# A change to a kernel

A Trainium2 kernel in raw Bass for eight cores. Each change is traced through the code before it is run; then its result is given, and at the end why.

## The inputs

From the reference program:

~~~python
D_MODEL = 1024
BATCH = 8
SEQ = 2048
DEPTH = 2
DEC_BATCH = 128
DEC_SEQ = 4
PAST_LEN = 16384
N_MIXERS = 2
N_RET_LAYERS = (DEPTH + 1) // 2
N_REC_LAYERS = DEPTH // 2
RET_HEADS = 4
RET_DK = D_MODEL // RET_HEADS
RET_DV = 2 * D_MODEL // RET_HEADS
RET_QK = RET_HEADS * RET_DK
RET_VDIM = RET_HEADS * RET_DV
RET_CHUNK = 128
ROPE_BASE = 10000.0
D_RNN = 1280
LRU_BLOCKS = 8
LRU_BS = D_RNN // LRU_BLOCKS
CONV_W = 4
LRU_C = 8.0
D_FF = 2816
ALPHA = (2.0 * DEPTH) ** 0.25
BETA = (8.0 * DEPTH) ** -0.25
LN_EPS = 1e-5
GN_EPS = 1e-6
def setup_inputs(seed: int = 0) -> dict:
    key = jax.random.key(seed)
    ks = jax.random.split(key, 32)
    f32 = jnp.float32
    nrm = lambda k, shape, s: jax.random.normal(k, shape, f32) * s
    u = jax.random.uniform(ks[24], (N_REC_LAYERS, D_RNN), f32, 0.9, 0.999)
    a0 = u ** (1.0 / LRU_C)
    return {
        'x_prompt': nrm(ks[0], (BATCH, SEQ, D_MODEL), 1.0),
        'x_sample': nrm(ks[1], (DEC_BATCH, DEC_SEQ, D_MODEL), 1.0),
        'state_ret': nrm(ks[2], (N_RET_LAYERS, DEC_BATCH, RET_HEADS, RET_DK, RET_DV), 0.5),
        'state_conv': nrm(ks[3], (N_REC_LAYERS, DEC_BATCH, CONV_W - 1, D_RNN), 1.0),
        'state_lru': nrm(ks[4], (N_REC_LAYERS, DEC_BATCH, D_RNN), 0.5),
        'ln_g': 1.0 + nrm(ks[5], (DEPTH, 3, D_MODEL), 0.02),
        'ln_b': nrm(ks[6], (DEPTH, 3, D_MODEL), 0.02),
        'ffn1_w_in': nrm(ks[7], (DEPTH, D_MODEL, 2 * D_FF), D_MODEL ** -0.5),
        'ffn1_w_out': nrm(ks[8], (DEPTH, D_FF, D_MODEL), BETA * D_FF ** -0.5),
        'ffn2_w_in': nrm(ks[9], (DEPTH, D_MODEL, 2 * D_FF), D_MODEL ** -0.5),
        'ffn2_w_out': nrm(ks[10], (DEPTH, D_FF, D_MODEL), BETA * D_FF ** -0.5),
        'ret_w_in': nrm(ks[11], (N_RET_LAYERS, D_MODEL, 2 * RET_QK + 2 * RET_VDIM), D_MODEL ** -0.5),
        'ret_gn_g': 1.0 + nrm(ks[12], (N_RET_LAYERS, RET_VDIM), 0.02),
        'ret_w_out': nrm(ks[13], (N_RET_LAYERS, RET_VDIM, D_MODEL), BETA * RET_VDIM ** -0.5),
        'rec_w_in': nrm(ks[14], (N_REC_LAYERS, D_MODEL, 2 * D_RNN), D_MODEL ** -0.5),
        'rec_conv_w': nrm(ks[15], (N_REC_LAYERS, CONV_W, D_RNN), CONV_W ** -0.5),
        'rec_conv_b': nrm(ks[16], (N_REC_LAYERS, D_RNN), 0.02),
        'rec_w_a': nrm(ks[17], (N_REC_LAYERS, LRU_BLOCKS, LRU_BS, LRU_BS), LRU_BS ** -0.5),
        'rec_b_a': nrm(ks[18], (N_REC_LAYERS, D_RNN), 0.02),
        'rec_w_i': nrm(ks[19], (N_REC_LAYERS, LRU_BLOCKS, LRU_BS, LRU_BS), LRU_BS ** -0.5),
        'rec_b_i': nrm(ks[20], (N_REC_LAYERS, D_RNN), 0.02),
        'rec_lam': jnp.log(a0) - jnp.log1p(-a0),
        'rec_w_out': nrm(ks[21], (N_REC_LAYERS, D_RNN, D_MODEL), BETA * D_RNN ** -0.5),
    }
~~~

## The kernel

This version passes the check below. Parts that the changes do not touch are left out, as marked.

~~~python
import math
from collections import deque
from contextlib import ExitStack
import numpy as np
import concourse.bass as bass
import concourse.mybir as mybir
from concourse.bass_utils import run_bass_kernel_spmd
F32 = mybir.dt.float32
BF16 = mybir.dt.bfloat16
AF = mybir.ActivationFunctionType
ALU = mybir.AluOpType
NCORES = 8
# ... lines 13 to 16 left out
DEC_T = 4
NSAMP = DEC_B // NCORES
NG = 2
PG = SEQ // NG
SG = NSAMP // NG
SCOL = SG * DEC_T
T = PG + SCOL
CN = 512
# ... lines 25 to 28 left out
RC = 10
# ... lines 30 to 46 left out
REG_C = 26880
# ... lines 48 to 52 left out
class Buf:
    __slots__ = ("name", "w", "r", "dsem", "wt", "rt", "we")
    def __init__(self, name):
        self.name = name
        self.w = None
        self.r = {}
        self.dsem = None
        self.wt = 0.0
        self.rt = 0.0
        self.we = None
class FW:
# ... lines 64 to 127 left out
    def dma(self, eng, out, in_, buf, write, is_output=False):
# ... lines 129 to 132 left out
        if buf.dsem is None:
            if buf.name not in self.named:
                self.named[buf.name] = self.new_dsem(buf.name)
            buf.dsem = self.named[buf.name]
        d = buf.dsem
# ... lines 138 to 140 left out
        if write:
            buf.w = tok
            buf.r = {}
        else:
            buf.r["dma" + str(id(d))] = tok
# ... lines 146 to 150 left out
    def replay(self, block):
# ... lines 152 to 159 left out
        @block.sync
        def _(e):
            run("sync", e)
        @block.scalar
        def _(e):
            run("act", e)
        @block.vector
        def _(e):
            run("dve", e)
        @block.gpsimd
        def _(e):
            run("pool", e)
        @block.tensor
# ... lines 173 to 177 left out
        self.on = False
class Pool:
    def __init__(self, name, items):
        self.name = name
        self.free = list(items)
    def put(self, it):
        self.free.append(it)
# ... lines 185 to 188 left out
class Dma:
    __slots__ = ("eng", "out", "in_", "buf", "write", "kb", "is_output")
    def __init__(self, eng, out, in_, buf, write, kb, is_output=False):
        self.eng, self.out, self.in_, self.buf, self.write, self.kb, self.is_output = eng, out, in_, buf, write, kb, is_output
# ... lines 193 to 205 left out
class Sched:
# ... lines 207 to 213 left out
    def spawn(self, gen, prio):
        s = Strand(gen, prio, self.seq)
        self.seq += 1
        self.strands.append(s)
        self.advance(s, None)
# ... lines 219 to 224 left out
    def start(self, r):
# ... lines 226 to 242 left out
        b = r.buf
        return max(t, (max(b.wt, b.rt) if r.write else b.wt) + HOP)
    def emit(self, r, t):
# ... lines 246 to 261 left out
        fw.dma(r.eng, r.out, r.in_, r.buf, r.write, r.is_output)
# ... lines 263 to 266 left out
        if r.write:
            r.buf.wt = done
            r.buf.we = "dma"
            r.buf.rt = 0.0
        else:
            r.buf.rt = max(r.buf.rt, done)
    def run(self):
        while self.strands:
            moved = True
            while moved:
                moved = False
                for s in sorted(self.strands, key=lambda s: (s.prio() if callable(s.prio) else s.prio, s.seq)):
                    r = s.req
                    if isinstance(r, Pool):
# ... lines 281 to 307 left out
            if best is None:
                if self.strands:
                    raise RuntimeError("stuck: " + "; ".join(f"{s.gen.__name__}:{s.req.name if isinstance(s.req, Pool) else s.req}" for s in self.strands))
# ... lines 311 to 314 left out
class Region:
# ... lines 316 to 340 left out
    def buf(self, name, dsem=None):
        b = Buf(name)
        b.r = dict(self.legacy)
        b.rt = self.lt
        b.dsem = dsem
        self.bufs.append(b)
        return b
    def alloc(self, shape_free, dtype):
        esz = 4 if dtype == F32 else 2
        n = int(np.prod(shape_free))
        nb = (n * esz + 31) // 32 * 32
        assert self.off + nb <= self.nbytes, f"region overflow {self.off}+{nb}>{self.nbytes}"
        a = self.ap[:, self.off // 4:(self.off + nb) // 4]
        self.off += nb
        if dtype != F32:
            a = a.bitcast(dtype)
        a = a[:, 0:n]
        if len(shape_free) == 2:
            a = a.rearrange("p (a b) -> p a b", a=shape_free[0])
        elif len(shape_free) == 3:
            a = a.rearrange("p (a b c) -> p a b c", a=shape_free[0], b=shape_free[1])
        return a
# ... lines 363 to 369 left out
CT_LAY, CT_W = _layout([("tri", 512), ("ksc", 16), ("kdec", 16), ("geps", 16), ("triS", 32), ("kscS", 4), ("kdecS", 4),
                        ("gepsS", 4), ("colmask", SG * 32), ("rowmask", SG), ("lneps", 1), ("quarter", 1), ("one", 1),
# ... lines 372 to 375 left out
def build_ctab():
    c = np.zeros((128, CT_W), np.float64)
    def put(name, a, rows=128):
        o, w = CT_LAY[name]
        c[0:rows, o:o + w] = a
# ... lines 381 to 394 left out
    bb, tt = m32 // 4, m32 % 4
    put("triS", ((tt[None, :] >= tt[:, None]) & (bb[None, :] == bb[:, None])).astype(np.float64), rows=32)
    put("kscS", np.stack([np.exp(-LGAM[h] * (tt + 1.0)) / 16.0 for h in range(HEADS)], 1), rows=32)
    put("kdecS", np.stack([np.exp(LGAM[h] * (3.0 - tt)) / 16.0 for h in range(HEADS)], 1), rows=32)
    put("gepsS", np.stack([GN_EPS * np.exp(-2.0 * LGAM[h] * (tt + 1.0)) for h in range(HEADS)], 1), rows=32)
    o, _ = CT_LAY["colmask"]
    for b in range(SG):
        c[:, o + b * 32:o + (b + 1) * 32] = (bb == b).astype(np.float64)[None, :]
    put("rowmask", (bb[:, None] == np.arange(SG)[None, :]).astype(np.float64), rows=32)
# ... lines 404 to 411 left out
def build_rot():
# ... lines 413 to 415 left out
    for g in range(NG):
        pos = np.concatenate([np.arange(g * PG, (g + 1) * PG), np.tile(PAST + np.arange(DEC_T), SG)]).astype(np.float32)
# ... lines 418 to 421 left out
def rec_gate_kcs():
    res = []
    for fo in range(5):
        lo, hi = fo * 128, fo * 128 + 127
# ... lines 426 to 430 left out
GATE_TILES = [(fo, kc) for fo in range(5) for kc in GATE_KCS[fo]]
REC_PAIRS = [(0, 1), (2, 3), (4,), (5, 6), (7, 8), (9,)]
def item_list():
    items = []
    def ffn(nm, l):
        items.extend((f"{nm}in{l}", j, 2048) for j in range(FJ))
        items.extend((f"{nm}out{l}", j, 2048) for j in range(11))
    ffn("f1", 0)
    for h in range(HEADS):
        items.extend(("ret", h * 8 + j, 2048) for j in range(8))
    ffn("f2", 0)
# ... lines 442 to 449 stand in the diff
ITEMS = item_list()
def fm(v, nchunk):
    return np.ascontiguousarray(v.reshape(nchunk, 128).T)
def tiles_of(W, nk, noc):
    t = W.reshape(nk, 128, noc, 128).transpose(2, 0, 1, 3).reshape(noc * nk, 128, 128)
    return t.reshape(-1, 16, 128, 128).transpose(0, 2, 1, 3).reshape(-1, 128, 2048)
def kc_cols(W):
    return W.reshape(KC, 128, W.shape[1]).transpose(1, 0, 2).reshape(128, KC * W.shape[1])
def prep_shared(inp):
    f = lambda a: np.ascontiguousarray(np.asarray(a, dtype=np.float32))
# ... lines 460 to 478 left out
    for nm, base in (("recg", 0), ("recx", D_RNN)):
        out = np.zeros((6, 128, 2048), np.float32)
        for k, pr in enumerate(REC_PAIRS):
            for n, F in enumerate(pr):
                out[k, :, n * 1024:(n + 1) * 1024] = kc_cols(W[:, base + F * 128:base + (F + 1) * 128])
        src[nm] = out
    out = np.zeros((4, 128, 2048), np.float32)
    for a, key in enumerate(("rec_w_a", "rec_w_i")):
        Wb = f(inp[key][0])
        for hf in range(2):
            dense = np.zeros((640, 640), np.float32)
            for nl in range(4):
                dense[nl * 160:(nl + 1) * 160, nl * 160:(nl + 1) * 160] = Wb[hf * 4 + nl]
            for n, (fo, kc) in enumerate(GATE_TILES):
                out[hf * 2 + a, :, n * 128:(n + 1) * 128] = dense[kc * 128:(kc + 1) * 128, fo * 128:(fo + 1) * 128]
    src["recgate"] = out
    src["recout"] = tiles_of(f(inp["rec_w_out"][0]), RC, 8)
    sh["wts"] = np.stack([src[nm][k] for nm, k, _ in ITEMS])
    pt = np.zeros((128, PT_W), np.float32)
    def put(name, a):
        o, w = PT_LAY[name]
        pt[:, o:o + w] = a
# ... lines 501 to 503 left out
    cw = f(inp["rec_conv_w"][0])
    put("conv_w", np.concatenate([fm(cw[j], RC) for j in range(4)], 1))
    put("conv_b", fm(f(inp["rec_conv_b"][0]), RC))
    put("b_a", fm(f(inp["rec_b_a"][0]), RC))
    put("b_i", fm(f(inp["rec_b_i"][0]), RC))
    put("lam", fm(f(inp["rec_lam"][0]), RC))
# ... lines 510 to 513 left out
def prep_core(inp, c):
    f = lambda a: np.asarray(a, dtype=np.float32)
    xp = f(inp["x_prompt"][c])
    xs = f(inp["x_sample"][c * NSAMP:(c + 1) * NSAMP]).reshape(NSAMP * DEC_T, D)
    xall = np.concatenate([xp, xs], axis=0)
    d = {"xT": np.ascontiguousarray(xall.reshape(SEQ + NSAMP * DEC_T, KC, 128).transpose(2, 1, 0))}
    d["sret"] = np.ascontiguousarray(f(inp["state_ret"][0, c * NSAMP:(c + 1) * NSAMP]))
    sc = f(inp["state_conv"][0, c * NSAMP:(c + 1) * NSAMP])
    d["sconvT"] = np.ascontiguousarray(sc.reshape(NG, SG, 3, RC, 128).transpose(0, 4, 3, 1, 2))
    sl = f(inp["state_lru"][0, c * NSAMP:(c + 1) * NSAMP])
    d["slruT"] = np.ascontiguousarray(sl.reshape(NG, SG, RC, 128).transpose(0, 3, 2, 1))
    return d
def build_program():
    nc = bass.Bass("TRN2", target_bir_lowering=False)
    NTOK = SEQ + NSAMP * DEC_T
    def din(name, shape):
        return nc.dram_tensor(name, list(shape), F32, kind="ExternalInput").ap()
    def dout(name, shape):
        return nc.dram_tensor(name, list(shape), F32, kind="ExternalOutput").ap()
    xT_d = din("xT", [128, KC, NTOK])
    sret_d = din("sret", [NSAMP, HEADS, DK, DV])
    sconv_d = din("sconvT", [NG, 128, RC, SG, 3])
    slru_d = din("slruT", [NG, 128, RC, SG])
# ... lines 537 to 543 left out
    convp_d = dout("convT_p", [128, RC, 3])
    convs_d = dout("convT_s", [NG, 128, RC, SG, 3])
    lrup_d = dout("lruT_p", [128, RC])
    lrus_d = dout("lruT_s", [NG, 128, RC, SG])
    st = ExitStack()
    with st:
        fw = FW(nc, st)
        sc = Sched(fw)
        def sb(name, shape, dt):
            return st.enter_context(nc.sbuf_tensor("s_" + name, list(shape), dt))
        xa_t = sb("xa", [128, KC, T], F32)
        xb_t = sb("xb", [128, KC, T], BF16)
        ring_t = [sb(f"wb{i}", [128, 2048], BF16) for i in range(RING)]
        s32_t = sb("s32", [128, HEADS, 2, DV], F32)
        ctab_t = sb("ctab", [128, CT_W], F32)
        ptab_t = sb("ptab", [128, PT_W], F32)
        pder_t = sb("pder", [128, 96 + 40], F32)
        ident_t = sb("ident", [128, 128], BF16)
        ones_t = sb("ones", [128, 128], BF16)
# ... lines 563 to 568 stand in the diff
        zqS_t = sb("zqS", [128, KC, SCOL], BF16)
        lnS_t = sb("lnS", [128, 2, SCOL], F32)
        tS_t = sb("tS", [128, KC, SCOL], F32)
        regA_t = sb("regA", [128, REG_A // 4], F32)
        regB_t = sb("regB", [128, REG_B // 4], F32)
        regC_t = sb("regC", [128, REG_C // 4], F32)
        ps_t = [st.enter_context(nc.psum_tensor(f"ps{i}", [128, 512], F32)) for i in range(8)]
        regs = [Region(regA_t[:], REG_A), Region(regB_t[:], REG_B)]
        regC = Region(regC_t[:], REG_C)
        PS = Pool("ps", [(ps_t[i], Buf(f"ps{i}")) for i in range(8)])
        FP = Pool("fp", [(fp_t[i], Buf(f"fp{i}")) for i in range(NFP)])
        ZQ = Pool("zq", [(zq_t[i], Buf(f"zq{i}")) for i in range(NZQ)])
        SA = Pool("sa", [(sa_t[i], Buf(f"sa{i}")) for i in range(4)])
        xa_b = [[Buf(f"xa{c}_{k}") for k in range(KC)] for c in range(2)] + [Buf("xaS")]
        xb_b = [[Buf(f"xb{c}_{k}") for k in range(KC)] for c in range(2)] + [Buf("xbS")]
        ring_b = [Buf(f"wb{i}") for i in range(RING)]
        s32_b = [[Buf(f"s32_{h}_{f}") for f in range(2)] for h in range(HEADS)]
        ctab_b, ptab_b, pder_b = Buf("ctab"), Buf("ptab"), Buf("pder")
        ident_b, ones_b, onesf_b = Buf("ident"), Buf("ones"), Buf("onesf")
        hc_b = [Buf(f"hc{i}") for i in range(RC)]
        cc_b = [Buf(f"cc{i}") for i in range(RC)]
        zqS_b, lnS_b, tS_b = Buf("zqS"), Buf("lnS"), Buf("tS")
# ... lines 591 to 623 left out
        def act(out, in_, func, reads, writes, bias=None, scale=None):
            def fn(e):
                kw = {}
                if bias is not None:
                    kw["bias"] = bias
                if scale is not None:
                    kw["scale"] = scale
                return e.activation(out=out, in_=in_, func=func, **kw)
            return Op("act", fn, tuple(reads), tuple(writes), 0.2 + width(out) * 0.00085 + (0.1 if scale is not None else 0), TAB.get(func))
        def tt(eng, out, a, b, op, reads, writes):
            n = width(out)
            cost = 0.15 + n * 0.00105 if eng == "dve" else 0.2 + n * 0.0022
            return Op(eng, lambda e: e.tensor_tensor(out=out, in0=a, in1=b, op=op), tuple(reads), tuple(writes), cost)
        def stt(eng, out, a, s, b, op0, op1, reads, writes):
            n = width(out)
            cost = 0.15 + n * 0.00105 if eng == "dve" else 0.2 + n * 0.0022
            return Op(eng, lambda e: e.scalar_tensor_tensor(out=out, in0=a, scalar=s, in1=b, op0=op0, op1=op1),
                      tuple(reads), tuple(writes), cost)
        def ts(eng, out, a, s1, s2, op0, op1, reads, writes):
            n = width(out)
            cost = 0.1 + n * 0.0009 if eng == "dve" else 0.2 + n * 0.0012
            def fn(e):
                if op1 is None:
                    return e.tensor_scalar(out=out, in0=a, scalar1=s1, scalar2=None, op0=op0)
                return e.tensor_scalar(out=out, in0=a, scalar1=s1, scalar2=s2, op0=op0, op1=op1)
            return Op(eng, fn, tuple(reads), tuple(writes), cost)
        def cp(eng, out, a, reads, writes):
            n = width(out)
            cost = 0.1 + n * 0.0009 if eng == "dve" else 0.15 + n * 0.0009
            return Op(eng, lambda e: e.tensor_copy(out=out, in_=a), tuple(reads), tuple(writes), cost)
        def mset(eng, out, val, writes):
            return Op(eng, lambda e: e.memset(out, val), (), tuple(writes), 0.1 + width(out) * 0.0005)
        MUL, ADD, SUB = ALU.mult, ALU.add, ALU.subtract
        def init():
            yield Dma("sync", ptab_t[:], ptab_d[:, :], ptab_b, True, 100)
            yield Dma("sync", ctab_t[:], ctab_d[:, :], ctab_b, True, 500)
            yield mset("dve", ones_t[:], 1.0 / D, (ones_b,))
            yield mset("dve", onesf_t[:], 1.0 / D, (onesf_b,))
            for h in range(HEADS):
                for f in range(2):
                    yield mset("pool", s32_t[:, h, f, :], 0.0, (s32_b[h][f],))
            for i in range(RC):
                yield mset("pool", hc_t[:, i:i + 1], 0.0, (hc_b[i],))
                yield mset("pool", cc_t[:, i, :], 0.0, (cc_b[i],))
            yield ts("dve", pder_t[:, 0:96], ptab_t[:, 0:96], ALPHA, None, MUL, None, (ptab_b,), (pder_b,))
            yield cp("dve", ident_t[:], CT("ident"), (ctab_b,), (ident_b,))
            yield act(PD(96, 106), PT("lam", 0, 10), AF.Exp, (ptab_b,), (pder_b,), scale=-1.0)
            yield act(PD(96, 106), PD(96, 106), AF.Ln, (pder_b, ctab_b), (pder_b,), bias=CT("one"), scale=1.0)
            yield ts("dve", PD(96, 106), PD(96, 106), -0.5 * LRU_C, None, MUL, None, (pder_b,), (pder_b,))
            yield ts("dve", PD(106, 116), PT("b_a", 0, 10), 0.5, None, MUL, None, (ptab_b,), (pder_b,))
            yield ts("dve", PD(116, 126), PT("b_i", 0, 10), 0.5, None, MUL, None, (ptab_b,), (pder_b,))
# ... lines 675 to 708 left out
        def xcols(g, ci):
            return g * PG + ci * CN if ci < 2 else SEQ + g * SCOL
        def loadx(th, g, kc, exb, exa):
# ... lines 712 to 715 left out
            if kc % 2:
                yield cp("pool", xb_t[:, kc, c0:c0 + CN], xs, (xa_b[ci][kc],), (xb_b[ci][kc],))
            else:
                yield act(xb_t[:, kc, c0:c0 + CN], xs, AF.Copy, (xa_b[ci][kc],), (xb_b[ci][kc],))
            exb[kc].on = True
            yield ts("dve", xs, xs, ALPHA, None, MUL, None, (xa_b[ci][kc],), (xa_b[ci][kc],))
            exa[kc].on = True
        def loadxS(g, exb, exa):
            xs = xa_t[:, :, PG:T]
            o = xcols(g, 2)
            yield Dma("sync", xs, xT_d[:, :, o:o + SCOL], xa_b[2], True, 128)
            yield act(xb_t[:, :, PG:T], xs, AF.Copy, (xa_b[2],), (xb_b[2],))
            exb.on = True
            yield ts("dve", xs, xs, ALPHA, None, MUL, None, (xa_b[2],), (xa_b[2],))
            exa.on = True
        def evac(th, oc, it, half, zc, xaev):
# ... lines 732 to 736 left out
            if half:
                yield stt("dve", xs, po[:, :], 0.5, xs, MUL, ADD, (pob, b), (b,))
            else:
                yield tt("dve", xs, po[:, :], xs, ADD, (pob, b), (b,))
            PS.put(it)
            zc[oc] += 1
        def evacS(it, half, zcS, xaev):
# ... lines 744 to 746 left out
            pv = po[:, 0:KC * SCOL].rearrange("p (k n) -> p k n", k=KC)
            if half:
                yield stt("dve", xs, pv, 0.5, xs, MUL, ADD, (pob, xa_b[2]), (xa_b[2],))
            else:
                yield tt("dve", xs, pv, xs, ADD, (pob, xa_b[2]), (xa_b[2],))
            PS.put(it)
            zcS[0] += 1
        def out_pass(th, nk, src, srcS, half, zc, zcS):
            t = 0
            itS = None
            while t < 8 * nk:
                w, wb = yield from getw(th)
                tt_ = 0
                while tt_ < 16 and t < 8 * nk:
# ... lines 761 to 772 left out
                    if th.samp:
# ... lines 774 to 780 left out
                        yield mm(itS[0][:, oc * SCOL:(oc + 1) * SCOL], itS[1], [(wts[i], ss[i][0]) for i in range(m)],
                                 [wb] + [s[1] for s in ss], start=(k == 0), stop=(k + m == nk))
                    if k + m == nk:
                        sc.spawn(evac(th, oc, it, half, zc, th.xa), -1)
# ... lines 785 to 787 left out
            if th.samp:
                sc.spawn(evacS(itS, half, zcS, th.xaS), -1)
        def ln_tail(th, kc, idx, final, g, y, exb, exa):
# ... lines 791 to 794 left out
            if not final:
                yield act(xb_t[:, kc, c0:c0 + CN], z, AF.Identity, (zb, ptab_b), (xb_b[ci][kc],), bias=lb, scale=lg)
                exb[kc].on = True
                def keep():
                    yield ts("dve", z, z, PD(idx * 8 + kc), PD(48 + idx * 8 + kc), MUL, ADD, (zb, pder_b), (zb,))
                    exa[kc].on = True
                sc.spawn(keep(), 3)
                return
            yt, yb = y
            yield act(yt[:, kc, :], yt[:, kc, :], AF.Identity, (yb[kc], ptab_b), (yb[kc],), bias=lb, scale=lg)
            o = xcols(g, ci)
            yield Dma("sync", yT_d[:, kc, o:o + CN], yt[:, kc, :], yb[kc], False, 256, True)
            if g + 1 < NG:
                yield from loadx(th, g + 1, kc, exb, exa)
        def ln(th, idx, final, g, zc, need, exb, exa):
# ... lines 810 to 814 left out
            fb = fp[1]
            zs = [xa_t[:, oc, c0:c0 + CN] for oc in range(KC)]
            zb = xa_b[ci]
            for oc in range(KC):
# ... lines 819 to 823 left out
                if oc == 1:
                    yield tt("pool", S, zs[0], zs[1], ADD, (zb[0], zb[1]), (fb,))
                elif 1 < oc < KC - 1:
                    yield tt("pool", S, S, zs[oc], ADD, (fb, zb[oc]), (fb,))
            p = yield PS
            yield mm(p[0][:, :], p[1], [(onesf_t[:], S), (onesf_t[:], zs[KC - 1])], (onesf_b, fb, zb[KC - 1]))
            yield act(vv, p[0][:, :], AF.Square, (p[1],), (fb,))
            yield tt("dve", vv, q[0][:, :], vv, SUB, (q[1], fb), (fb,))
            PS.put(q)
            yield act(vv, vv, AF.Ln, (fb, ctab_b), (fb,), bias=CT("lneps"), scale=1.0)
            yield act(vv, vv, AF.Exp, (fb,), (fb,), scale=-0.5)
            yield stt("dve", S, p[0][:, :], -1.0, vv, MUL, MUL, (p[1], fb), (fb,))
            PS.put(p)
            y = None
            if final:
                r = regs[ci]
                r.reset()
                y = (r.alloc([KC, CN], F32), [r.buf(f"y{ci}_{k}") for k in range(KC)])
                if th.samp:
                    th.yS = (r.alloc([KC, SCOL], F32), r.buf("yS"))
            left = [KC]
            def apply(kc):
                yield tt("dve", zs[kc], zs[kc], vv, MUL, (zb[kc], fb), (zb[kc],))
                if final:
                    yield tt("dve", y[0][:, kc, :], zs[kc], S, ADD, (zb[kc], fb), (y[1][kc],))
                else:
                    yield tt("dve", zs[kc], zs[kc], S, ADD, (zb[kc], fb), (zb[kc],))
# ... lines 851 to 853 left out
                yield from ln_tail(th, kc, idx, final, g, y, exb, exa)
            for kc in range(KC):
                sc.spawn(apply(kc), -0.9 + 0.05 * kc)
        def lnS(th, idx, final, g, zcS, need, exb, exa):
# ... lines 858 to 861 left out
            p, pb = it
            yield mm(p[:, 0:SCOL], pb, [(onesf_t[:], xa_t[:, kc, PG:T]) for kc in range(KC)], (onesf_b, zb))
            yield act(zqS_t[:], z, AF.Square, (zb,), (zqS_b,))
            yield mm(p[:, SCOL:2 * SCOL], pb, [(ones_t[:], zqS_t[:, kc, :]) for kc in range(KC)], (ones_b, zqS_b))
            r, nm = lnS_t[:, 0, :], lnS_t[:, 1, :]
            yield act(r, p[:, 0:SCOL], AF.Square, (pb,), (lnS_b,))
            yield tt("dve", r, p[:, SCOL:2 * SCOL], r, SUB, (pb, lnS_b), (lnS_b,))
            yield act(r, r, AF.Ln, (lnS_b, ctab_b), (lnS_b,), bias=CT("lneps"), scale=1.0)
            yield act(r, r, AF.Exp, (lnS_b,), (lnS_b,), scale=-0.5)
            yield stt("dve", nm, p[:, 0:SCOL], -1.0, r, MUL, MUL, (pb, lnS_b), (lnS_b,))
            PS.put(it)
            sh = [128, KC, SCOL]
            yield tt("dve", z, z, r.unsqueeze(1).broadcast_to(sh), MUL, (zb, lnS_b), (zb,))
            yield tt("dve", z, z, nm.unsqueeze(1).broadcast_to(sh), ADD, (zb, lnS_b), (zb,))
# ... lines 876 to 931 left out
        def ffn(th, idx, final, g, pre=None):
            ci, c0 = th.ci, th.c0
            yield from wait_x(th)
# ... lines 935 to 990 left out
        def state_loader(g, C):
            for h in range(HEADS):
                for b in range(SG):
                    for fc in range(2):
                        u = yield C["SST"]
                        yield Dma("sync", u[0], sret_d[g * SG + b, h, fc * 128:(fc + 1) * 128, :], u[1], True, 256)
                        C["raw"].append(u)
        def state_caster(C):
            for _ in range(HEADS * SG * 2):
# ... lines 1000 to 1002 left out
                yield act(s[0], u[0], AF.Copy, (u[1],), (s[1],))
                C["units"].append((u, s))
        def rope(g, C, its, n, c0, dst, db, ev, pv=None):
# ... lines 1006 to 1014 left out
            t1, t2, fb = fp[0][:, 0, 0:n], fp[0][:, 1, 0:n], fp[1]
            for half, (ca, cb, op) in enumerate(((cos, sin, SUB), (sin, cos, ADD))):
                yield tt("dve", t1, p1, ca, MUL, (p1b, rb), (fb,))
                yield tt("dve", t2, p2, cb, MUL, (p2b, rb), (fb,))
# ... lines 1019 to 1021 left out
                yield tt("pool", dst[:, half, :], t1, t2, op, (fb,), (db,))
# ... lines 1023 to 1028 left out
        def rstd(gs, gb, lo, n, eps, m):
            mean, var = gs[0:m, lo:lo + n, 6], gs[0:m, lo:lo + n, 7]
            r, nm = gs[0:m, lo:lo + n, 8], gs[0:m, lo:lo + n, 9]
            yield tt("dve", r, var, eps, ADD, (gb, ctab_b), (gb,))
            yield act(r, r, AF.Ln, (gb,), (gb,))
            yield act(r, r, AF.Exp, (gb,), (gb,), scale=-0.5)
            yield stt("dve", nm, mean, -1.0, r, MUL, MUL, (gb,), (gb,))
        def ret_chunk(th, g, h, R, ev, done):
            ci = th.ci
            first = g == 0 and ci == 0
# ... lines 1039 to 1051 left out
            for j in range(4):
# ... lines 1053 to 1056 left out
                yield stt("dve", sT[:, so:so + n], it[0][:, 0:n], CT("ksc", h * 4 + j, h * 4 + j + 1), CT("tri", 0, n), MUL, MUL,
# ... lines 1058 to 1062 left out
            if not first:
                yield act(sbf[:, :, :], s32_t[:, h, :, :], AF.Copy, s32_b[h], (R["sbf"][1],), scale=QC[h])
# ... lines 1065 to 1067 left out
            for i in range(4):
# ... lines 1069 to 1071 left out
                if not first:
# ... lines 1073 to 1076 left out
                if i % 2 == 1:
                    sc.spawn(ret_gn(th, h, R, i - 1), -1.5)
            for f in range(2):
# ... lines 1080 to 1083 left out
                if first:
                    yield cp("dve", s, it[0][:, :], (it[1],), (s32_b[h][f],))
                else:
                    yield stt("dve", s, s, CD[h], it[0][:, :], MUL, ADD, (it[1], s32_b[h][f]), (s32_b[h][f],))
# ... lines 1088 to 1102 left out
            for vc in range(4):
                yield ev["g"][vc]
                q16 = trb[vc // 2][0][:].bitcast(BF16)
                yield stt("dve", sg[:, vc, :], q16[:, (vc % 2) * 512:(vc % 2 + 1) * 512], PT("gn_g", h * 4 + vc), sg[:, vc, :], MUL, MUL,
                          (trb[vc // 2][1], ptab_b, R["sg"][1][vc]), (R["sg"][1][vc],))
# ... lines 1108 to 1110 left out
        def ret_gn(th, h, R, i0):
# ... lines 1112 to 1117 left out
            yield from rstd(gs, gb[i0 // 2], i0, 2, CT("geps", h * 4 + i0, h * 4 + i0 + 2), 128)
# ... lines 1119 to 1124 left out
        def ret_samp(th, g, h, R, C, ev, done):
# ... lines 1126 to 1136 left out
            for f in range(2):
                yield tt("pool", qsm[:, f, :, :], qS[:, f, :].unsqueeze(1).broadcast_to([128, SG, 32]),
                         CT("colmask").rearrange("p (a b) -> p a b", a=SG), MUL, (R["qS"][1], ctab_b), (qsmb,))
            it = yield PS
            yield mm(it[0][0:32, 0:32], it[1], [(kS[:, f, :], qS[:, f, :]) for f in range(2)], (R["kS"][1], R["qS"][1]))
            yield stt("dve", sTS[0:32, :], it[0][0:32, 0:32], CT("kscS", h, h + 1, rows=32), CT("triS", rows=32), MUL, MUL,
# ... lines 1143 to 1148 left out
            for b in range(SG):
                kb = yield C["KDB"]
                yield ts("pool", kb[0][0:32, :], kdS[0:32, :], CT("rowmask", b, b + 1, rows=32), None, MUL, None,
                         (R["kdS"][1], ctab_b), (kb[1],))
                left = [2]
                for f in range(2):
                    yield lambda: len(C["units"]) > 0
                    u, s = C["units"].popleft()
                    yield mm(po[0][0:32, :], po[1], [(qsm[:, f, b, :], s[0])], (qsmb, s[1]), start=False,
                             stop=(b == SG - 1 and f == 1))
                    C["SSB"].put(s)
                    sc.spawn(ret_unit(g, h, b, f, u, kb, left, R, C, n), 2)
            yield Op("dve", lambda e: e.bn_stats(out=gs[0:32, 4, 0:6], in_=po[0][0:32, :]), (po[1],), (gb,), 0.69)
            yield Op("dve", lambda e: e.bn_aggr(out=gs[0:32, 4, 6:8], in_=gs[0:32, 4, 0:6]), (gb,), (gb,), 0.18)
            yield from rstd(gs, gb, 4, 1, CT("gepsS", h, h + 1, rows=32), 32)
# ... lines 1164 to 1170 left out
            for vc in range(4):
                yield stt("dve", sgS[:, vc, :], p16[:, vc * 32:(vc + 1) * 32], PT("gn_g", h * 4 + vc), sgS[:, vc, :], MUL, MUL,
                          (it[1], ptab_b, R["sgS"][1]), (R["sgS"][1],))
            PS.put(it)
            yield lambda: n[0] == 2 * SG
            done.on = True
        def ret_unit(g, h, b, f, u, kb, left, R, C, n):
# ... lines 1178 to 1182 left out
            yield stt("dve", u[0], u[0], CDS[h], it[0][:, :], MUL, ADD, (it[1], u[1]), (u[1],))
            PS.put(it)
            n[0] += 1
            yield Dma("sync", rets_d[g * SG + b, h, f * 128:(f + 1) * 128, :], u[0], u[1], False, 256, True)
            C["SST"].put(u)
        def retention(th, idx, g):
            ci, c0 = th.ci, th.c0
            yield from wait_x(th)
# ... lines 1191 to 1194 left out
            def new(nm, shape, dt=BF16, nb=None):
                R[nm] = (r.alloc(shape, dt), r.buf(f"{nm}{ci}") if nb is None else [r.buf(f"{nm}{ci}_{i}") for i in range(nb)])
# ... lines 1197 to 1205 left out
            if th.samp:
                new("qS", [2, SCOL])
                new("kS", [2, SCOL])
                new("kdS", [256])
                new("vS", [DV])
                new("sgS", [4, SCOL])
# ... lines 1212 to 1217 left out
            for h in range(HEADS):
# ... lines 1219 to 1223 left out
                for a in ("q", "k"):
                    w, wb = yield from getw(th)
# ... lines 1226 to 1231 left out
                    sc.spawn(rope(g, C, its, CN, c0, R[a + "T"][0], R[a + "T"][1], ev[a]), -1)
                    if th.samp:
# ... lines 1234 to 1237 left out
                        sc.spawn(rope(g, C, (it,), SCOL, PG, R[a + "S"][0], R[a + "S"][1], ev[a + "S"],
                                      (it[0][:, 0:32], it[0][:, 32:64])), -1)
                    th.pos += 1
                sc.spawn(ret_chunk(th, g, h, R, ev, done), -2)
                if th.samp:
                    sc.spawn(ret_samp(th, g, h, R, C, ev, doneS), 2.5)
                w0, wb0 = yield from getw(th)
# ... lines 1245 to 1250 left out
                for c in range(4):
                    it = yield PS
                    yield mm(it[0][:, :], it[1], [(xs[kc][:, c * 128:(c + 1) * 128], wv[kc]) for kc in range(KC)], [wb0, wb1] + xb_b[ci])
                    sc.spawn(evac_copy(it, R["v"][0][:, c, :], it[0][:, :], R["v"][1][c], AF.Copy, ev["v"][c]), -1)
                if th.samp:
                    it = yield PS
                    yield mm(it[0][0:32, :], it[1], [(xS[kc], wv[kc]) for kc in range(KC)], [wb0, wb1, xb_b[2]])
                    sc.spawn(evac_copy(it, R["vS"][0][0:32, :], it[0][0:32, :], R["vS"][1], AF.Copy, ev["vS"]), -1)
                th.pos += 2
                itS = None
                for vc in range(4):
                    if vc % 2 == 0:
                        w, wb = yield from getw(th)
# ... lines 1264 to 1267 left out
                    sc.spawn(evac_copy(it, R["sg"][0][:, vc, :], it[0][:, :], R["sg"][1][vc], AF.Silu, ev["g"][vc]), -1)
                    if th.samp:
# ... lines 1270 to 1273 left out
                        if vc == 3:
                            sc.spawn(evac_copy(itS, R["sgS"][0], itS[0][:, 0:128].rearrange("p (a b) -> p a b", a=4), R["sgS"][1],
# ... lines 1276 to 1285 left out
                yield from out_pass(th, 4, lambda k: (R["sg"][0][:, k, :], R["sg"][1][k], on),
                                    (lambda k: (R["sgS"][0][:, k, :], R["sgS"][1], on)) if th.samp else None, False, zc, zcS)
            after()
        conv_seq = [0] * RC
        lru_seq = [0] * RC
        def rec_begin(g):
            regC.reset()
            C = {"a": []}
            for ci in range(2):
                n = CN + (SCOL if ci else 0)
                C["a"].append((regC.alloc([5, n], F32), [regC.buf(f"ra{ci}_{i}") for i in range(5)]))
            C["cvs"] = (regC.alloc([RC, SG * 3], F32), regC.buf("cvs"))
            C["xps"] = (regC.alloc([RC, SG * 7], F32), [regC.buf(f"xps{i}") for i in range(RC)])
            C["lrs"] = (regC.alloc([RC, SG], F32), regC.buf("lrs"))
            C["lro"] = (regC.alloc([RC, SG], F32), regC.buf("lro"))
            C["t8"] = (regC.alloc([SG], F32), regC.buf("t8"))
            C["pre"] = Ev()
            shared["rec"] = C
            def go():
                yield Dma("sync", C["cvs"][0], sconv_d[g].rearrange("p r b t -> p r (b t)"), C["cvs"][1], True, 120)
                yield Dma("sync", C["lrs"][0], slru_d[g], C["lrs"][1], True, 40)
                yield cp("pool", C["xps"][0].rearrange("p r (b t) -> p r b t", b=SG)[:, :, :, 0:3],
                         C["cvs"][0].rearrange("p r (b t) -> p r b t", b=SG), (C["cvs"][1],), C["xps"][1])
                C["pre"].on = True
            sc.spawn(go(), 2)
        def rec_conv(th, g, F, it, itS, so, xc, xcb, ev, lastS):
            ci = th.ci
            first = g == 0 and ci == 0
            p, pb = it
            x, xbuf = xc
            cw = [PT("conv_w", j * 10 + F) for j in range(4)]
            C = shared["rec"]
            yield act(x[:, 0:CN], p[:, :], AF.Identity, (pb, ptab_b), (xbuf,), bias=PT("conv_b", F), scale=cw[3])
            for s in (1, 2, 3):
# ... lines 1320 to 1328 stand in the diff
                yield C["pre"]
                xp = C["xps"][0][:, F, :].rearrange("p (b t) -> p b t", b=SG)
                xpb = C["xps"][1][F]
                yield act(xp[:, :, 3:7], itS[0][:, so:so + SCOL].rearrange("p (b t) -> p b t", b=SG), AF.Copy, (itS[1],), (xpb,))
                if lastS:
                    PS.put(itS)
# ... lines 1335 to 1341 stand in the diff
            n = CN + (SCOL if th.samp else 0)
            fp = yield FP
            ti, fb = fp[0][:, 0, 0:n], fp[1]
            yield act(a[:, 0:CN], ir[0][:, :], AF.Tanh, (ir[1], pder_b), (ab,), bias=PD(106 + F), scale=0.5)
            PS.put(ir)
            yield act(ti[:, 0:CN], ii[0][:, :], AF.Tanh, (ii[1], pder_b), (fb,), bias=PD(116 + F), scale=0.5)
            PS.put(ii)
            if th.samp:
                yield act(a[:, CN:n], iS[0][:, 0:SCOL], AF.Tanh, (iS[1], pder_b), (ab,), bias=PD(106 + F), scale=0.5)
                yield act(ti[:, CN:n], iS[0][:, SCOL:2 * SCOL], AF.Tanh, (iS[1], pder_b), (fb,), bias=PD(116 + F), scale=0.5)
                PS.put(iS)
            yield stt("dve", xc[0], ti, 1.0, xc[0], ADD, MUL, (fb, xc[1]), (xc[1],))
            FP.put(fp)
            yield act(a, a, AF.Exp, (ab, pder_b), (ab,), bias=PD(96 + F), scale=PD(96 + F))
            ev.on = True
        def rec_scan(th, g, F, a, ab, xc, gh, ghb, evg, evf):
            ci = th.ci
            n = CN + (SCOL if th.samp else 0)
            C = shared["rec"]
            u, ub = xc
            fp = yield FP
            sq, hs, fb = fp[0][:, 0, 0:n], fp[0][:, 1, 0:n], fp[1]
            yield tt("pool", sq, a, a, MUL, (ab,), (fb,))
            yield act(sq, sq, AF.Sqrt, (fb, ctab_b), (fb,), bias=CT("quarter"), scale=-0.25)
            yield tt("dve", u, u, sq, MUL, (ub, fb), (ub,))
            if th.samp:
                yield C["pre"]
# ... lines 1369 to 1377 stand in the diff
            yield cp("act", hc_t[:, F:F + 1], hs[:, CN - 1:CN], (fb,), (hc_b[F],)) if False else \
                cp("pool", hc_t[:, F:F + 1], hs[:, CN - 1:CN], (fb,), (hc_b[F],))
            lru_seq[F] = g * 2 + ci + 1
            if th.samp:
# ... lines 1382 to 1388 stand in the diff
            ci, c0 = th.ci, th.c0
            yield from wait_x(th)
            C = shared["rec"]
            r = regs[ci]
            r.reset()
            n = CN + (SCOL if th.samp else 0)
            gh = r.alloc([RC, n], BF16)
            ghb = [r.buf(f"gh{ci}_{F}") for F in range(RC)]
            xct = r.alloc([5, n], F32)
            xcbt = r.alloc([5, n], BF16)
            xcs = [(xct[:, i, :], r.buf(f"xc{ci}_{i}")) for i in range(5)]
            xcbs = [(xcbt[:, i, :], r.buf(f"xcb{ci}_{i}")) for i in range(5)]
            at, abs_ = C["a"][ci]
            evg = [Ev() for _ in range(RC)]
            evf = [Ev() for _ in range(RC)]
            xs = [xb_t[:, kc, c0:c0 + CN] for kc in range(KC)]
            xS = [xb_t[:, kc, PG:T] for kc in range(KC)]
            for hf in range(2):
                evc = [Ev() for _ in range(5)]
                evr = [Ev() for _ in range(5)]
# ... lines 1409 to 1416 stand in the diff
                            it = yield PS
                            w3 = w[:, m * 1024:(m + 1) * 1024].rearrange("p (k c) -> p k c", k=KC)
                            yield mm(it[0][:, :], it[1], [(w3[:, kc, :], xs[kc]) for kc in range(KC)], [wb] + xb_b[ci])
                            lastS = m == len(REC_PAIRS[k]) - 1
                            if th.samp:
                                if itS is None:
                                    itS = yield PS
                                yield mm(itS[0][:, m * 32:m * 32 + 32], itS[1], [(w3[:, kc, :], xS[kc]) for kc in range(KC)],
                                         [wb, xb_b[2]])
                            fl = F - hf * 5
                            if kind == "x":
                                sc.spawn(rec_conv(th, g, F, it, itS, m * 32, xcs[fl], xcbs[fl], evc[fl], lastS), -1)
# ... lines 1429 to 1434 stand in the diff
                    yield lambda: ths[0].pos > i1
                yield lambda: loaded[i1]
                wi, wib = ring_t[i1 % RING], ring_b[i1 % RING]
                t = 0
                for fo in range(5):
                    kcs = GATE_KCS[fo]
                    for kc in kcs:
                        yield evc[kc]
                    ir = yield PS
                    ii = yield PS
                    iS = (yield PS) if th.samp else None
                    F = hf * 5 + fo
                    rd = [xcbs[kc][1] for kc in kcs]
                    for a, (it, w, wb) in enumerate(((ir, wa, wab), (ii, wi, wib))):
                        wt = [w[:, (t + i) * 128:(t + i + 1) * 128] for i in range(len(kcs))]
                        yield mm(it[0][:, :], it[1], [(wt[i], xcbs[kc][0][:, 0:CN]) for i, kc in enumerate(kcs)], [wb] + rd)
                        if th.samp:
                            yield mm(iS[0][:, a * 32:a * 32 + 32], iS[1], [(wt[i], xcbs[kc][0][:, CN:n]) for i, kc in enumerate(kcs)],
                                     [wb] + rd)
                    t += len(kcs)
                    sc.spawn(rec_gate(th, F, fo, ir, ii, iS, at[:, fo, :], abs_[fo], xcs[fo], evr[fo]), -1)
                th.pos += 2
                def scans(hf=hf, evr=evr):
                    for fo in range(5):
# ... lines 1459 to 1466 stand in the diff
            after()
            if th.samp:
                def fin():
                    yield cp("pool", C["cvs"][0].rearrange("p r (b t) -> p r b t", b=SG),
                             C["xps"][0].rearrange("p r (b t) -> p r b t", b=SG)[:, :, :, 4:7], C["xps"][1], (C["cvs"][1],))
                    yield Dma("sync", convs_d[g].rearrange("p r b t -> p r (b t)"), C["cvs"][0], C["cvs"][1], False, 120, True)
                    yield Dma("sync", lrus_d[g], C["lro"][0], C["lro"][1], False, 40, True)
                sc.spawn(fin(), 3)
                if g == NG - 1:
                    def fin2():
                        yield Dma("sync", convp_d[:, :, :], cc_t[:], CCALL, False, 15, True)
                        yield Dma("sync", lrup_d[:, :], hc_t[:], HCALL, False, 5, True)
                    for b, al in ((cc_b, CCALL), (hc_b, HCALL)):
# ... lines 1480 to 1482 left out
                    sc.spawn(fin2(), 3)
        CCALL, HCALL = Buf("ccall"), Buf("hcall")
        def rec_gelu(th, F, it, itS, so, gh, ghb, ev, lastS):
            yield act(gh[:, F, 0:CN], it[0][:, :], AF.Gelu_apprx_tanh, (it[1],), (ghb,))
            PS.put(it)
            if th.samp:
                yield act(gh[:, F, CN:CN + SCOL], itS[0][:, so:so + SCOL], AF.Gelu_apprx_tanh, (itS[1],), (ghb,))
# ... lines 1490 to 1492 left out
        def thread(th):
            for g in range(NG):
                lead = th.ci == 0
                yield from ffn(th, 0, False, g, (lambda: ret_begin(g)) if lead else None)
                yield from retention(th, 1, g)
                yield from ffn(th, 2, False, g)
                yield from ffn(th, 3, False, g, (lambda: rec_begin(g)) if lead else None)
                yield from rglru(th, 4, g)
                yield from ffn(th, 5, True, g)
        sc.spawn(init(), -5)
        for kc in range(KC):
            sc.spawn(loadx(ths[0], 0, kc, ths[0].xb, ths[0].xa), -4)
        for kc in range(KC):
            sc.spawn(loadx(ths[1], 0, kc, ths[1].xb, ths[1].xa), -3)
        def startS():
            yield from loadxS(0, XS0[0], XS0[1])
        XS0 = (ths[1].xbS, ths[1].xaS)
        sc.spawn(startS(), -3)
        sc.spawn(loader(), 0)
        sc.spawn(thread(ths[0]), ths[0].prio)
        sc.spawn(thread(ths[1]), ths[1].prio)
        sc.run()
        fw.finish()
        with nc.Block() as block:
            fw.replay(block)
# ... lines 1518 to 1550 left out
~~~

## The check

Each version is built for the chip and then run in the instruction-level simulator with its race detector on. The run must end, and the outputs must be finite and agree with the reference within bounds. A version can fail by a data race, a semaphore race, a deadlock, NaN or inf, wrong values, a read of memory that it has not written, or a refusal by the build. The simulator fills memory that was never written with NaN and refuses most reads of bytes that still belong to an earlier tile. The race detector takes semaphore waits and drains, with what follows from them, as order. Queue order serves between TensorE's matmuls and transposes, except in the row-tile case below; on another engine it does not order a compute instruction's write after an earlier compute instruction's read, whatever the distance. It also counts as data races, when nothing orders them, two engines on one PSUM bank and 32-partition quadrant, reads included; two matmuls from different row tiles of one tiling mode into one bank and quadrant; and two Pool instructions in which different Q7 cores both read or both write the same 16 partitions, the cores being counted from each operand's start partition. A wait on an engine's compute instruction covers its earlier compute instructions. Most reads of SBUF or PSUM bytes last written under another tensor's name are refused, padding included.

## Change 1, to the kernel above

~~~diff
--- before.py
+++ after.py
@@ -442,8 +442,10 @@
     ffn("f1", 1)
     for hf in range(2):
         items.extend(("recx", k, 1024 * len(REC_PAIRS[k])) for k in range(hf * 3, hf * 3 + 3))
-        items.extend(("recg", k, 1024 * len(REC_PAIRS[k])) for k in range(hf * 3, hf * 3 + 3))
+        first, last = (range(3), range(0)) if hf == 0 else (range(3, 4), range(4, 6))
+        items.extend(("recg", k, 1024 * len(REC_PAIRS[k])) for k in first)
         items.extend(("recgate", hf * 2 + k, 128 * len(GATE_TILES)) for k in range(2))
+        items.extend(("recg", k, 1024 * len(REC_PAIRS[k])) for k in last)
     items.extend(("recout", k, 2048) for k in range(5))
     ffn("f2", 1)
     return items
@@ -563,6 +565,8 @@
         onesf_t = sb("onesf", [128, 128], F32)
         hc_t = sb("hc", [128, RC], F32)
         cc_t = sb("cc", [128, RC, 3], F32)
+        bnd_t = sb("bnd", [128, RC, 3], F32)
+        bnd_b = [Buf(f"bnd{i}") for i in range(RC)]
         fp_t = [sb(f"fp{i}", [128, 2, CN + SCOL], F32) for i in range(NFP)]
         zq_t = [sb(f"zq{i}", [128, CN], BF16) for i in range(NZQ)]
         sa_t = [sb(f"sa{i}", [128, CN], BF16) for i in range(4)]
@@ -1320,9 +1324,12 @@
                 yield stt("dve", x[:, s:CN], p[:, 0:CN - s], cw[3 - s], x[:, s:CN], MUL, ADD, (pb, ptab_b, xbuf), (xbuf,))
             yield lambda: conv_seq[F] == g * 2 + ci
             if not first:
-                for s in (1, 2, 3):
-                    yield stt("dve", x[:, 0:s], cc_t[:, F, 3 - s:3], cw[3 - s], x[:, 0:s], MUL, ADD, (cc_b[F], ptab_b, xbuf), (xbuf,))
-            yield cp("dve", cc_t[:, F, :], p[:, CN - 3:CN], (pb,), (cc_b[F],))
+                bt, bb = bnd_t[:, F, :], bnd_b[F]
+                yield ts("pool", bt[:, 0:3], cc_t[:, F, 0:3], cw[0], None, MUL, None, (cc_b[F], ptab_b), (bb,))
+                yield stt("pool", bt[:, 0:2], cc_t[:, F, 1:3], cw[1], bt[:, 0:2], MUL, ADD, (cc_b[F], ptab_b, bb), (bb,))
+                yield stt("pool", bt[:, 0:1], cc_t[:, F, 2:3], cw[2], bt[:, 0:1], MUL, ADD, (cc_b[F], ptab_b, bb), (bb,))
+                yield tt("dve", x[:, 0:3], x[:, 0:3], bt, ADD, (bb, xbuf), (xbuf,))
+            yield act(cc_t[:, F, :], p[:, CN - 3:CN], AF.Copy, (pb,), (cc_b[F],))
             PS.put(it)
             conv_seq[F] = g * 2 + ci + 1
             if th.samp:
@@ -1335,7 +1342,7 @@
                 xv = x[:, CN:CN + SCOL].rearrange("p (b t) -> p b t", b=SG)
                 yield act(xv, xp[:, :, 3:7], AF.Identity, (xpb, ptab_b), (xbuf,), bias=PT("conv_b", F), scale=cw[3])
                 for j in (2, 1, 0):
-                    yield stt("dve", xv, xp[:, :, j:j + 4], cw[j], xv, MUL, ADD, (xpb, ptab_b, xbuf), (xbuf,))
+                    yield stt("pool", xv, xp[:, :, j:j + 4], cw[j], xv, MUL, ADD, (xpb, ptab_b, xbuf), (xbuf,))
             yield cp("pool", xcb[0], x, (xbuf,), (xcb[1],))
             ev.on = True
         def rec_gate(th, F, fo, ir, ii, iS, a, ab, xc, ev):
@@ -1369,9 +1376,9 @@
                 a0 = a[:, CN:n].rearrange("p (b t) -> p b t", b=SG)[:, :, 0]
                 u0 = u[:, CN:n].rearrange("p (b t) -> p b t", b=SG)[:, :, 0]
                 t8, t8b = C["t8"]
-                yield tt("dve", t8, a0, C["lrs"][0][:, F, :], MUL, (ab, C["lrs"][1]), (t8b,))
-                yield tt("dve", u0, u0, t8, ADD, (ub, t8b), (ub,))
-                yield mset("dve", a0, 0.0, (ab,))
+                yield tt("pool", t8, a0, C["lrs"][0][:, F, :], MUL, (ab, C["lrs"][1]), (t8b,))
+                yield tt("pool", u0, u0, t8, ADD, (ub, t8b), (ub,))
+                yield mset("pool", a0, 0.0, (ab,))
             yield lambda: lru_seq[F] == g * 2 + ci
             yield Op("dve", lambda e: e.tensor_tensor_scan(out=hs, data0=a, data1=u, initial=hc_t[:, F:F + 1], op0=MUL, op1=ADD),
                      (ab, ub, hc_b[F]), (fb,), 0.1 + n * 0.0022)
@@ -1382,7 +1389,7 @@
                 yield cp("pool", C["lro"][0][:, F, :], hs[:, CN:n].rearrange("p (b t) -> p b t", b=SG)[:, :, DEC_T - 1], (fb,),
                          (C["lro"][1],))
             yield evg
-            yield tt("dve", gh, gh, hs, MUL, (fb, ghb), (ghb,))
+            yield tt("pool", gh, gh, hs, MUL, (fb, ghb), (ghb,))
             FP.put(fp)
             evf.on = True
         def rglru(th, idx, g):
@@ -1409,8 +1416,8 @@
                 if hf == 1:
                     for fo in range(5):
                         yield evf[fo]
-                for kind in ("x", "g"):
-                    for k in range(hf * 3, hf * 3 + 3):
+                def block(kind, ks):
+                    for k in ks:
                         w, wb = yield from getw(th)
                         itS = None
                         for m, F in enumerate(REC_PAIRS[k]):
@@ -1429,6 +1436,8 @@
                             else:
                                 sc.spawn(rec_gelu(th, F, it, itS, m * 32, gh, ghb[F], evg[F], lastS), -1)
                         th.pos += 1
+                yield from block("x", range(hf * 3, hf * 3 + 3))
+                yield from block("g", range(3) if hf == 0 else range(3, 4))
                 wa, wab = yield from getw(th)
                 i1 = th.pos + 1
                 if ci == 1:
@@ -1459,8 +1468,10 @@
                         yield evr[fo]
                     for fo in range(5):
                         F = hf * 5 + fo
-                        sc.spawn(rec_scan(th, g, F, at[:, fo, :], abs_[fo], xcs[fo], gh[:, F, :], ghb[F], evg[F], evf[F]), -0.5 + 0.01 * fo)
+                        sc.spawn(rec_scan(th, g, F, at[:, fo, :], abs_[fo], xcs[fo], gh[:, F, :], ghb[F], evg[F], evf[F]), -0.5 - (0.6 if ci == 0 else 0) + 0.01 * fo)
                 sc.spawn(scans(), -0.5)
+                if hf == 1:
+                    yield from block("g", range(4, 6))
             zc, zcS, after = begin_ln(th, idx, False, g, 1)
             yield from out_pass(th, RC, lambda k: (gh[:, k, 0:CN], ghb[k], evf[k]),
                                 (lambda k: (gh[:, k, CN:n], ghb[k], evf[k])) if th.samp else None, False, zc, zcS)
~~~

### Trace

1. Hunks in order.
 - `item_list`: half 1 becomes recx 3-5, recg 3, two recgate, recg 4-5.
 - New `bnd_t` [128, 10, 3] F32 with `bnd_b`: 120 bytes per partition.
 - `rec_conv`: the chunk-boundary taps move from three DVE `stt` on `x` to three Pool ops on `bnd` plus one DVE add. The copy of `p[:, CN - 3:CN]` (a PSUM bank) into `cc_t` moves from DVE to ACT. The sample taps move from DVE to Pool.
 - `rec_scan`: `t8`, `u0`, the `a0` memset and the final `gh` product move to Pool.
 - `rglru`: the loop becomes `block(kind, ks)`, called in the new order. Scans get a new priority. Blocks g 4-5 come after the half-1 scans are spawned.

2. Does the weight order agree with the consumer? Half 0 items are recx 0,1,2, recg 0,1,2, gate 0,1. The code runs `block("x", range(0, 3))`, `block("g", range(3))`, then two gate tiles with `th.pos += 2`. Half 1 items are recx 3,4,5, recg 3, gate 2,3, recg 4,5. The code runs x 3-5, `range(3, 4)`, the gates, then `block("g", range(4, 6))` under `if hf == 1`. Then recout. Each block adds one to `th.pos` per tile. `ITEMS` also drives `sh["wts"]`, so host data follows. The count is unchanged: 16 before recout in both versions.

3. Is the boundary arithmetic the same? Old: s=1 adds cc[2]·cw2 to x[0]; s=2 adds cc[1:3]·cw1 to x[0:2]; s=3 adds cc[0:3]·cw0 to x[0:3]. New: `bt[:, 0:3]` = cc[0:3]·cw0, `bt[:, 0:2]` gains cc[1:3]·cw1, `bt[:, 0:1]` gains cc[2]·cw2, and all three are added to x[0:3]. The totals are equal up to rounding. All three bytes of `bnd` for F are written by the `ts` before anything reads them, and every op names `bb`. No uninitialised read.

4. Are the Pool operands legal? `cc_t`, `bnd_t`, `ptab_t`, `xps`, `x`, `lrs`, `t8`, `gh` and `hs` are all SBUF, so the rule that GpSimd cannot touch PSUM is kept. The ACT copy takes `p`, which ACT may read. `ts("pool", ...)` with a [P,1] scalar already appears with `rowmask`. No printed passing line gives `stt` to Pool, though its cost has a branch for a non-DVE engine; the Trainium skill does not say whether Pool takes that instruction. This stays a smaller risk of refusal.

5. Pool against Pool: every new operand starts at partition 0 and spans 128 partitions, so core k touches the same 16 partitions each time. Same-engine read-after-write and write-after-read (the read of `a0` for `t8`, then the memset of `a0`) need a wait from `FW`. The names are declared: `ab` is read by the `tt` and written by `mset`, `t8b` written then read. The waits are made in lines left out, but each dependency is a declared conflict of reader and writer on one Buf.

6. Can the scans starve something? At half 1, F = 5,6 come from g tile 3, already consumed. F = 7,8,9 may each hold an FP item at `yield evg` until tiles 4 and 5. Those blocks need PS and weights; `rec_gelu` takes no FP. Thread 1's `rec_gate` holds three PS banks while it asks for FP, so with three or fewer FP items eight banks could fill: 3 + 3 + 2. `NFP` and `RING` are in omitted lines. Thread 0 reaches tile 4 directly after `th.pos += 2`, and thread 1's gates wait on `ths[0].pos > i1`, so thread 0 has the head start. Not shown to deadlock, not excluded.

7. Does half 1's rewrite of `xcs` wait? It starts after `evf[fo]` for F = 0..4, and g 0,1,2 cover F = 0..4 in half 0. These events can fire. `gh` is read by `out_pass` through `evf[k]` and `ghb[k]`, now with a Pool writer, which is a declared write.

8. Now the PSUM bank of `it`. Its accesses in `rec_conv` were: ACT Identity from `p` into `x`; DVE `stt` for s = 1,2,3 reading `p` and `x`; DVE `cp` from `p`. The first ACT read is ordered before the DVE reads because DVE reads `xbuf`, which ACT wrote. The last copy sat on DVE with the other three reads, so no second engine was involved.

9. New: `yield act(cc_t[:, F, :], p[:, CN - 3:CN], AF.Copy, (pb,), (cc_b[F],))`. What orders this ACT read after the three DVE reads of the same bank? Its declared read is `pb`, last written by the PE matmul, before all of them. Its declared write is `cc_b[F]`. On the first trip (g = 0, ci = 0) the last writer is Pool's memset from `init` and nobody has read it. On a later trip the readers are the three Pool ops on `bnd`, which read `cc_b[F]`, `ptab_b` and `bb`, never `xbuf`. So ACT waits for PE, Pool and its own earlier work, not for DVE.

10. Could something else carry the order? `yield lambda: conv_seq[F] == g * 2 + ci` is a condition of the Python scheduler, not a semaphore. The DVE add into `x[:, 0:3]` follows the taps but ACT does not read `x` here. `PS.put(it)` follows both. ACT may happen to wait on DVE for another strand, yet 10 columns × 4 chunks give 40 instances and nothing ties such a wait to these taps.

11. Is a pair of reads a fault? The PSUM page of the Trainium skill says ScalarE and VectorE on one bank and quadrant at once raise `PSUM_COLLISION`, reads against reads included. The check counts it too. For s = 3 DVE reads p[:, 0:509] while ACT may read p[:, 509:512]; disjoint columns do not help, since the bank is one. `Buf` keeps `w` and a dictionary `r`; a plain read adds to `r`. Whether `FW.op` adds a wait between two engines' reads of a PSUM Buf is in lines 64 to 127, left out. The printed two-engine readers, such as `ln`'s Square then `stt` on `p`, are chained through a data Buf (`fb`), so they do not show such a rule.

12. The end DMA of `cc_t` uses `CCALL`, filled in lines left out. All last writes of `cc_b` are now on ACT, one engine, as they were on DVE; nothing printed breaks it.

13. Weighing: order, arithmetic and names hold. Pool `stt` legality and the FP pool size are open, minor risks. The unordered ACT and DVE reads of one PSUM bank in `rec_conv` are met at the first convolution column and repeat 40 times; only an unseen rule in `FW` would order them. The forecast is a data race on a PSUM bank.

Verdict before the run: it fails with a data race (chance of passing: 40 in 100).

### Result

The version was refused by the build.

~~~text
ValueError: I-11754: Engine Pool is invalid for TensorScalarPtr instruction. Must be DVE. A scalar_tensor_tensor runs only on the Vector engine (DVE), and the compiler refuses the program. Use nc.vector.scalar_tensor_tensor
  line 169, in replay: @block.gpsimd
  line 171, in _: run("pool", e)
  line 158, in run: ins = ent[1](e)
  line 644, in <lambda>: return Op(eng, lambda e: e.scalar_tensor_tensor(out=out, in0=a, scalar=s, in1=b, op0=op0, op1=op1),
~~~

## Trying a fix

The message refuses `scalar_tensor_tensor` on Pool; its line 644 is the lambda in `stt`, reached through `run("pool", e)`. Step 4 left this legality open. The change made three such calls: two on `bt` and the sample taps on `xv`; all must go. A repair on Pool needs multiply, then add, through scratch no other strand overwrites. Pool already runs `ts` with a pointer scalar and `tt`, so one scratch row per F in `regC` keeps the taps off DVE. Two further slips are mended. Step 9's ACT read of `p` gains `xbuf`. The single `t8` relied on DVE order: on Pool, another strand may overwrite it while `u0` waits for DVE's `u`; it becomes one row per F.

~~~diff
--- before.py
+++ after.py
@@ -1303,5 +1303,6 @@
             C["lrs"] = (regC.alloc([RC, SG], F32), regC.buf("lrs"))
             C["lro"] = (regC.alloc([RC, SG], F32), regC.buf("lro"))
-            C["t8"] = (regC.alloc([SG], F32), regC.buf("t8"))
+            C["t8"] = (regC.alloc([RC, SG], F32), [regC.buf(f"t8_{i}") for i in range(RC)])
+            C["tap"] = (regC.alloc([RC, SCOL], F32), [regC.buf(f"tap{i}") for i in range(RC)])
             C["pre"] = Ev()
             shared["rec"] = C
@@ -1327,8 +1328,10 @@
                 bt, bb = bnd_t[:, F, :], bnd_b[F]
                 yield ts("pool", bt[:, 0:3], cc_t[:, F, 0:3], cw[0], None, MUL, None, (cc_b[F], ptab_b), (bb,))
-                yield stt("pool", bt[:, 0:2], cc_t[:, F, 1:3], cw[1], bt[:, 0:2], MUL, ADD, (cc_b[F], ptab_b, bb), (bb,))
-                yield stt("pool", bt[:, 0:1], cc_t[:, F, 2:3], cw[2], bt[:, 0:1], MUL, ADD, (cc_b[F], ptab_b, bb), (bb,))
+                tp, tpb = C["tap"][0][:, F, :], C["tap"][1][F]
+                for s in (2, 1):
+                    yield ts("pool", tp[:, 0:s], cc_t[:, F, 3 - s:3], cw[3 - s], None, MUL, None, (cc_b[F], ptab_b), (tpb,))
+                    yield tt("pool", bt[:, 0:s], bt[:, 0:s], tp[:, 0:s], ADD, (bb, tpb), (bb,))
                 yield tt("dve", x[:, 0:3], x[:, 0:3], bt, ADD, (bb, xbuf), (xbuf,))
-            yield act(cc_t[:, F, :], p[:, CN - 3:CN], AF.Copy, (pb,), (cc_b[F],))
+            yield act(cc_t[:, F, :], p[:, CN - 3:CN], AF.Copy, (pb, xbuf), (cc_b[F],))
             PS.put(it)
             conv_seq[F] = g * 2 + ci + 1
@@ -1342,6 +1345,9 @@
                 xv = x[:, CN:CN + SCOL].rearrange("p (b t) -> p b t", b=SG)
                 yield act(xv, xp[:, :, 3:7], AF.Identity, (xpb, ptab_b), (xbuf,), bias=PT("conv_b", F), scale=cw[3])
+                tv = C["tap"][0][:, F, :].rearrange("p (b t) -> p b t", b=SG)
+                tvb = C["tap"][1][F]
                 for j in (2, 1, 0):
-                    yield stt("pool", xv, xp[:, :, j:j + 4], cw[j], xv, MUL, ADD, (xpb, ptab_b, xbuf), (xbuf,))
+                    yield ts("pool", tv, xp[:, :, j:j + 4], cw[j], None, MUL, None, (xpb, ptab_b), (tvb,))
+                    yield tt("pool", xv, xv, tv, ADD, (xbuf, tvb), (xbuf,))
             yield cp("pool", xcb[0], x, (xbuf,), (xcb[1],))
             ev.on = True
@@ -1376,5 +1382,5 @@
                 a0 = a[:, CN:n].rearrange("p (b t) -> p b t", b=SG)[:, :, 0]
                 u0 = u[:, CN:n].rearrange("p (b t) -> p b t", b=SG)[:, :, 0]
-                t8, t8b = C["t8"]
+                t8, t8b = C["t8"][0][:, F, :], C["t8"][1][F]
                 yield tt("pool", t8, a0, C["lrs"][0][:, F, :], MUL, (ab, C["lrs"][1]), (t8b,))
                 yield tt("pool", u0, u0, t8, ADD, (ub, t8b), (ub,))
~~~

No Pool `stt` remains. `regC` then holds 26560 of 26880 bytes. `conv_seq[F]` and the strand's own order keep each `tap` row with one user, and every scratch read follows a declared write. The ACT copy now waits for the DVE taps through `xbuf`, and each `t8` row has one strand. The refused version had already passed scheduling, but more Pool work shifts the order, so an FP or PSUM hold, or an unseen slip in left-out lines, stays possible. A pass is likely. Chance of passing: 77 in 100.

The patched version passed the check.

The pass confirms that with no `stt` left on Pool the build accepts the program, and the check finds no fault; the patched version was not run on a chip. The patch cures the refusal and keeps the taps on Pool. It takes 1568 more bytes of `regC`, and each former `stt` on Pool becomes a `ts` and a `tt`, one more Pool instruction. Reading `xbuf` makes the ACT copy wait for DVE, an overlap given up. That hunk and the `t8` rows were not tested alone, so neither is proven needed.

## Why change 1 failed

The rule comes from the message: `scalar_tensor_tensor` runs only on the Vector engine. `stt` only wraps a lambda in an `Op`, and no printed line of the helper or the scheduler compares the instruction kind with the engine, and the traceback places the refusal in `replay`. Before the change these taps were `stt("dve", ...)`, which protected them.

On a chip. The build refuses this version, so no program exists and nothing reaches a chip.

The trace in hindsight. Step 4 reached the place and left it open as "a smaller risk of refusal". It was right that no printed passing line gives `stt` to Pool. It leaned on the helper's non-DVE cost branch, which is only a Python estimate. Every printed `stt` before the change names "dve", while `tt`, `ts`, `cp` and `mset` do appear on "pool". That contrast pointed at an instruction limit.

Step 13 also ranked wrongly. A refusal comes before any simulator run and, if true, is certain on every schedule, so it precedes a possible race.

The race forecast in steps 9 to 11, an ACT copy of `p[:, CN - 3:CN]` beside DVE reads of the same bank, is neither confirmed nor refuted. The build stopped before it could be run, and the patched version orders that copy through `xbuf`; `FW`'s rule for two readers is in lines left out. Step 6's feared hold of banks did not occur: the traceback lies in `replay`, after `sc.run()`, so the refused version had already passed scheduling, and the patched version finished without a deadlock.

Step 5 checked declared conflicts on `t8b` but not whether another strand may overwrite the shared `t8` between its write and its read. Declared names order the accesses as they are emitted and do not keep such a pair together. No run tested the shared `t8` on Pool.

Step 3 speaks of "three bytes of `bnd`" for F; they are three F32 values, 12 bytes per partition, and its conclusion that all are written first still holds.

To carry over. When a change moves work to Pool, check each instruction kind, not just its operands' memory: `scalar_tensor_tensor` is refused there, while `tensor_scalar` and `tensor_tensor` stand on Pool in the passing code. A helper that accepts an engine name proves nothing about it.
